# A change to a kernel

A Trainium2 kernel in Tile for eight cores. Each change is traced through the code before it is run; then its result is given, and at the end why.

## The inputs

From the reference program:

~~~python
D_MODEL = 1024
BATCH = 1
SEQ = 256
DEPTH = 2
HEAD_DIM = 64
SB_HEADS = (3 * D_MODEL) // (8 * HEAD_DIM)
FOX_HEADS = (3 * D_MODEL) // (8 * HEAD_DIM)
SB_DIM = SB_HEADS * HEAD_DIM
FOX_DIM = FOX_HEADS * HEAD_DIM
POOL_WINDOWS = (2, 4, 8, 16)
POOL_DIM = D_MODEL // 4
POOL_GROUP = POOL_DIM // len(POOL_WINDOWS)
MIX_DIM = SB_DIM + FOX_DIM + POOL_DIM
SPLIT_POINTS = [SB_DIM, 2 * SB_DIM, 3 * SB_DIM,
                3 * SB_DIM + FOX_DIM, 3 * SB_DIM + 2 * FOX_DIM, 3 * SB_DIM + 3 * FOX_DIM,
                3 * SB_DIM + 3 * FOX_DIM + FOX_HEADS]
C_IN = 3 * SB_DIM + 3 * FOX_DIM + FOX_HEADS + POOL_DIM
Q_BLOCK = 128
MEM_LEN = 256
XA_HEADS = 4
XA_HEAD_DIM = D_MODEL // XA_HEADS
D_FF = ((8 * D_MODEL // 3 + 255) // 256) * 256
N_EXPERTS = 8
TOP_K = 2
MOE_BLOCK = 256
N_DENSE = (DEPTH + 1) // 2
N_MOE = DEPTH // 2
EPS = 1e-6
kernel_name = 'hymba_sb_fox_pool_moe_trunk'
_drawn_inputs = setup_float32
def setup_float32(seed: int = 0) -> dict:
    key = jax.random.key(0)
    ks = jax.random.split(key, 26)
    f32 = jnp.float32
    def nrm(k, shape, fan_in):
        return jax.random.normal(k, shape, f32) * (fan_in ** -0.5)
    def gain(k, shape):
        return 1.0 + 0.05 * jax.random.normal(k, shape, f32)
    return {
        'x': jax.random.normal(ks[0], (BATCH, SEQ, D_MODEL), f32),
        'mem': jax.random.normal(ks[1], (BATCH, MEM_LEN, D_MODEL), f32),
        'mix_norm_pre': gain(ks[2], (DEPTH, D_MODEL)),
        'mix_norm_post': gain(ks[3], (DEPTH, D_MODEL)),
        'w_in': nrm(ks[4], (DEPTH, D_MODEL, C_IN), D_MODEL),
        'b_forget': 2.0 + 0.5 * jax.random.normal(ks[5], (DEPTH, FOX_HEADS), f32),
        'pool_w': nrm(ks[6], (DEPTH, len(POOL_WINDOWS), POOL_GROUP, POOL_GROUP), POOL_GROUP),
        'pool_scale': 1.0 + 0.1 * jax.random.normal(ks[7], (DEPTH, POOL_DIM), f32),
        'w_out': nrm(ks[8], (DEPTH, MIX_DIM, D_MODEL), MIX_DIM),
        'xa_norm_pre': gain(ks[9], (DEPTH, D_MODEL)),
        'xa_norm_post': gain(ks[10], (DEPTH, D_MODEL)),
        'mem_norm': gain(ks[11], (DEPTH, D_MODEL)),
        'xa_wq': nrm(ks[12], (DEPTH, D_MODEL, D_MODEL), D_MODEL),
        'xa_wkv': nrm(ks[13], (DEPTH, D_MODEL, 2 * D_MODEL), D_MODEL),
        'xa_wo': nrm(ks[14], (DEPTH, D_MODEL, D_MODEL), D_MODEL),
        'ffn_norm_pre': gain(ks[15], (DEPTH, D_MODEL)),
        'ffn_norm_post': gain(ks[16], (DEPTH, D_MODEL)),
        'dense_w_gate': nrm(ks[17], (N_DENSE, D_MODEL, D_FF), D_MODEL),
        'dense_w_up': nrm(ks[18], (N_DENSE, D_MODEL, D_FF), D_MODEL),
        'dense_w_down': nrm(ks[19], (N_DENSE, D_FF, D_MODEL), D_FF),
        'router_w': nrm(ks[20], (N_MOE, D_MODEL, N_EXPERTS), D_MODEL),
        'moe_w_gate': nrm(ks[21], (N_MOE, N_EXPERTS, D_MODEL, D_FF), D_MODEL),
        'moe_w_up': nrm(ks[22], (N_MOE, N_EXPERTS, D_MODEL, D_FF), D_MODEL),
        'moe_w_down': nrm(ks[23], (N_MOE, N_EXPERTS, D_FF, D_MODEL), D_FF),
    }
def setup_float32(seed=0):
    import zlib
    import numpy as np
    out = dict(_drawn_inputs(seed))
    spreads = {}
    factors = {}
    for name, (base, spread) in spreads.items():
        noise = np.random.default_rng([zlib.crc32(name.encode()), seed]).standard_normal(out[name].shape)
        drawn = base * np.exp(spread * noise) if base else spread * noise
        out[name] = __import__('jax').numpy.asarray(drawn.astype(out[name].dtype))
    for name, factor in factors.items():
        out[name] = (out[name] * factor).astype(out[name].dtype)
    return out
def setup_inputs():
    return {k: jnp.asarray(v).astype(jnp.bfloat16) for k, v in setup_float32(0).items()}
~~~

## The kernel

This version passes the check below. Parts that the changes do not touch are left out, as marked.

~~~python
import numpy as np
import ml_dtypes
import concourse.bass as bass
from concourse import mybir
A8 = ("core_a", "core_b", "hbm")
H4 = ("core_a", "core_b")
BF = mybir.dt.bfloat16
FA = mybir.dt.float16
F32 = mybir.dt.float32
ALU = mybir.AluOpType
ACTF = mybir.ActivationFunctionType
AX = mybir.AxisListType
GROUPS = [list(range(8))]
D = 1024
# ... lines 15 to 21 stand in the diff
        "pool_w": (None, "hbm", None, None),
        "pool_scale": (None, "hbm"),
        "xa_wq": (None, "hbm", H4),
        "xa_wo": (None, H4, "hbm"),
# ... lines 26 to 40 stand in the diff
    c16[:, 3] = np.where(f > p, NEG, 0.0)
    c16[:, 4] = -(p >= f).astype(np.float32)
# ... lines 43 to 50 stand in the diff
            win = (2, 4, 8, 16)[2 * (c % 2) + g]
            cnt = np.minimum(t + 1, win)
            s = np.arange(256)[:, None]
            b = ((s <= t) & (s > t - win)).astype(np.float32) - (s == t) * cnt
            band[c, :, g, :256] = b[:128]
            band[c, :, g, 256:] = b[128:, 128:]
            pc[c, 64 * g:64 * g + 64, :256] = 1.0 / cnt
        if c < 6:
            pc[c, :, 256 + c] = 1.0
# ... lines 60 to 66 stand in the diff
    nc = tc.nc
    out = outs[0]
    c16_np, band_np, pc_np = _consts()
    c16_d = nc.inline_tensor(c16_np, name="kc16")
    band_d = nc.inline_tensor(band_np, name="kband")
    pc_d = nc.inline_tensor(pc_np, name="kpc")
    V, S, T, G, Q = nc.vector, nc.scalar, nc.tensor, nc.gpsimd, nc.sync
    ET = mybir.EngineType
    def mm(o, l, r, start, stop):
        return T.matmul(o, l, r, start=start, stop=stop, skip_group_check=True)
    gates = []
    def after(inst):
        gates.append(inst)
    def ld(o, i):
        d = Q.dma_start(out=o, in_=i)
        while gates:
            g = gates.pop()
            tc.add_manual_dep(d.ins, g.ins.name, mybir.DependencyInfo(mybir.DependencyClass.Sync, mybir.DependencyReason.DATA), reason="gate")
        return d
    with tc.sbuf_pool(name="cst", bufs=1) as cst, tc.sbuf_pool(name="big", bufs=1) as big, \
            tc.sbuf_pool(name="wk", bufs=1) as wk, tc.psum_pool(name="ps", bufs=8) as pp, \
# ... lines 88 to 101 stand in the diff
        gst = wk.tile([128, 128], BF, name="gst")
# ... lines 103 to 113 stand in the diff
            return wq, wo
        wqo0 = load_wqo(0)
# ... lines 116 to 122 stand in the diff
            ld(wi[:, :, 256:320], w[:, :, bass.ds(pid * 64 + 768 + is6 * 1158 + is7 * 64, 64)])
            ld(wi[:, :, 320:384], w[:, :, bass.ds(pid * 64 + 1920 + is6 * 70 + is7 * 64, 64)])
# ... lines 125 to 151 stand in the diff
            ld(wt[64:128, 0:m], w[384 + 256 * n:384 + 256 * n + 64 * m].rearrange("(r p) d -> p r d", p=64))
            if n == 1:
                ld(wt[:, 2:4], w[768:1024].rearrange("(r p) d -> p r d", p=128))
            return wt
        identh = cst.tile([128, 128], FA, name="identh")
        c32 = cst.tile([128, 6, 128], F32, name="c32")
        epsb = cst.tile([128, 1], F32, name="epsb")
        pw = cst.tile([128, 2, 128], BF, name="pw")
        G.memset(pw[:], 0.0)
        V.memset(epsb[:], EPS)
# ... lines 162 to 168 stand in the diff
                S.activation(ss[:, a:a + 1], ss[:, a:a + 1], ACTF.Exp, scale=-0.5)
                V.tensor_scalar(dst[:, a], src[:, a], ss[:, a:a + 1], None, op0=ALU.mult)
        gain = cst.tile([128, 114], F32, name="gain")
        def gv(nm, l):
            n = NORMS.index(nm)
            return gain[:, 16 * n + 8 * l:16 * n + 8 * l + 8]
        def gb(nm, l, w=32):
            return gv(nm, l).unsqueeze(2).to_broadcast([128, 8, w])
        def trans_gain(src, gname, l, dst):
            for k in range(0, 8, 4):
# ... lines 179 to 182 left out
                for kk in range(4):
                    g1 = gv(gname, l)[:, k + kk:k + kk + 1]
                    if kk % 2:
                        S.activation(dst[:, k + kk], tp[:, kk * 256:kk * 256 + 256], ACTF.Copy, scale=g1)
                    else:
                        V.tensor_scalar(dst[:, k + kk], tp[:, kk * 256:kk * 256 + 256], g1, None, op0=ALU.mult)
                yield
        xn = wk.tile([128, 2, D], FA, tag="xn", name="xn")
        norm_tok(xs, xn)
        gps = ps(BF, 1024)
        T.transpose(gps[:, 0:114], gst[0:114, :], ident[0:114, 0:114])
        V.tensor_copy(gain[:], gps[:, 0:114])
        hn = wk.tile([128, 8, 8, 32], FA, tag="hn", name="hn")
        for _ in trans_gain(xn, "mix_norm_pre", 0, hn[:].rearrange("p k r f -> p k (r f)")):
            pass
        wkv0 = load_wkv(0)
        band = cst.tile([128, 2, 384], BF, name="band")
        ld(band[:], band_d[bass.ds(pid, 1), :, :, :].squeeze(0))
        for g in range(2):
            ld(pw[64 * g:64 * g + 64, :, 64 * g:64 * g + 64], ins["pool_w"][:, g].rearrange("l i o -> i l o"))
        wr0 = load_wout_rows(0)
        rw16 = cst.tile([128, 8, 8], BF, name="rw16")
        ld(rw16[:], ins["router_w"][0].rearrange("(k p) e -> p k e", p=128))
        def rstd_of(sq, n, tag):
            ssp = ps()
            for k in range(8):
                mm(ssp[:, 0:n], ones, sq[:, k], k == 0, k == 7)
            ln = wk.tile([128, n], F32, tag=tag + "ln", name="ln")
            S.activation(ln[:], ssp[:, 0:n], ACTF.Ln, bias=epsb[:])
            rs = wk.tile([128, n], F32, tag=tag + "rs", name="rs")
            S.activation(rs[:], ln[:], ACTF.Exp, scale=-0.5)
            return rs
        def bc8(ap, n=32):
            return ap.unsqueeze(1).to_broadcast([128, 8, n])
        h = cst.tile([128, 8, 32], F32, name="h")
        def post_norm(cps, gname, l):
            sq = wk.tile([128, 8, 32], BF, tag="sq", name="sq")
            S.activation(sq[:], cps, ACTF.Square)
            cg = wk.tile([128, 8, 32], F32, tag="cg", name="cg")
            V.tensor_tensor(cg[:], cps, gb(gname, l), op=ALU.mult)
            rs = rstd_of(sq[:], 32, "n")
            V.tensor_tensor(cg[:], cg[:], bc8(rs[:]), op=ALU.mult)
            V.tensor_tensor(h[:], h[:], cg[:], op=ALU.add)
        def pre_norm(gname, l, dst, dst32=None):
            sq = wk.tile([128, 8, 32], BF, tag="sq", name="sq")
            S.activation(sq[:], h[:], ACTF.Square)
            hg = wk.tile([128, 8, 32], F32, tag="hg", name="hg")
            V.tensor_tensor(hg[:], h[:], gb(gname, l), op=ALU.mult)
            rs = rstd_of(sq[:], 32, "n")
            V.tensor_tensor(dst, hg[:], bc8(rs[:]), op=ALU.mult)
            if dst32 is not None:
                V.tensor_tensor(dst32, hg[:], bc8(rs[:]), op=ALU.mult)
        class Exchange:
            def __init__(self, outs, stream=None):
                self.outs = outs
                with tc.collective(replica_groups=GROUPS, shared_outs=outs, sems=1, stream=stream) as self.cc:
                    self.cc.wait_entry_barrier(synchronizes=outs)
            def go(self, pairs):
                (recv,) = self.cc.sems
                inc = 0
                for o, i, kw in pairs:
                    inc += self.cc.remote_dma_broadcast_einops(o, i, remote_sem=recv, **kw)
                self.cc.wait_inc(recv, inc, acquire=self.outs)
        class GatherHn:
            def __init__(self, kmajor):
                self.hn, self.kmajor = wk.tile([128, 8, 8, 32], FA, tag="hn", name="hn"), kmajor
                self.x = Exchange([self.hn[:]])
            def go(self, src):
                if self.kmajor:
                    self.x.go([(self.hn[:], src, dict(repeat="R p k f -> S p k R f"))])
                else:
                    self.x.go([(self.hn[:].rearrange("p r k f -> p r (k f)"), src.rearrange("p k f -> p (k f)"), dict(repeat="R p f -> S p R f"))])
                return self.hn
        class Reduce:
            def __init__(self, dt):
                self.yg, self.dt = wk.tile([128, 8, 256], dt, tag="yg", name="yg"), dt
                self.x = Exchange([self.yg[:]])
            def go(self, yb):
                self.x.go([(self.yg[:], yb[:].rearrange("p r k f -> p r (k f)"), dict(rearrange="R p S f -> S p R f"))])
            def sum(self):
                cp = ps()
                idn = identh[:] if self.dt == FA else ident
                for r in range(8):
                    i = mm(cp[:, 0:256], idn, self.yg[:, r, :], r == 0, r == 7)
                    if r == 0:
                        after(i)
# ... lines 269 to 276 stand in the diff
        mn = wk.tile([128, 2, D], FA, tag="mn", name="mn")
        MVs = {}
        def fold(l, weights):
            wkv, (wq, wo) = weights
            mnT = wk.tile([128, 8, 256], FA, tag="mnT", name="mnT")
            yield from trans_gain(mn, "mem_norm", l, mnT[:])
            wqT = wk.tile([128, 2, 512], BF, tag="wqT", name="wqT")
            tp = ps(BF, 1024)
# ... lines 285 to 290 left out
            mv = MVs[l] = wk.tile([128, 2048], FA, tag="mv", name="mv")
            def kv(n):
                kp = ps()
                for j in range(2):
                    for k in range(8):
                        mm(kp[:, j * 256:j * 256 + 256], wkv[:, n, k, j * 128:j * 128 + 128], mnT[:, k, :], k == 0, k == 7)
                    yield
                S.activation(kvT[:, n], kp[:].rearrange("p (j f) -> p j f", j=2), ACTF.Copy)
            yield from kv(0)
            for q in range(2):
                mp = ps()
                for k in range(2):
                    for j in range(2):
                        mm(mp[:, k * 256:k * 256 + 256], wqT[:, j, (2 * q + k) * 128:(2 * q + k) * 128 + 128], kvT[:, 0, j, :], j == 0, j == 1)
                S.activation(mv[:, q * 512:q * 512 + 512], mp[:], ACTF.Copy, scale=1.0 / 16)
                yield
            yield from kv(1)
            for m in range(2):
                mp = ps()
                for j in range(2):
                    mm(mp[:], kvT[:, 1, j, m * 128:m * 128 + 128], wo[:, j, :], j == 0, j == 1)
                V.tensor_copy(mv[:, 1024 + m * 512:1024 + m * 512 + 512], mp[:])
                yield
        def mixer(l, hn, wi, fill):
# ... lines 315 to 321 stand in the diff
            S.activation(qk[:, 0], qp[:, 0:256], ACTF.Copy, scale=0.125)
            V.tensor_copy(qk[:, 1], qp[:, 256:512])
            fill[0]()
            vp = ps()
            for a in range(2):
                for k in range(8):
                    mm(vp[:, 256 * a:256 * a + 134], hn[:, k, 128 * a:128 * a + 128], wi[:, k, 256:390], k == 0, k == 7)
            vp = vp[:].rearrange("p (a c) -> p a c", a=2)
            q, kk = qk[:, 0], qk[:, 1]
            zs = ps()
            mm(zs[:, 0:256], kk[0:64, 0:128], q[0:64, :], True, False)
            mm(zs[:, 256:384], kk[0:64, 128:256], q[0:64, 128:256], False, False)
            dz = zs[:, 0:384].rearrange("p (a b) -> p a b", b=128)
            mm(dz[:, 0:3:2, :], ident, negs.unsqueeze(1).to_broadcast([128, 2, 128]), False, False)
            lg = ps()
            mm(lg[:, 0:128], q[64:128, 0:128], kk[64:128, 0:128], True, False)
            mm(lg[:, 128:384], q[64:128, 128:256], kk[64:128, :], False, False)
            dl = lg[:, 0:384].rearrange("p (a b) -> p a b", b=128)
            mm(dl[:, 0:3:2, :], ident, negf.unsqueeze(1).to_broadcast([128, 2, 128]), False, False)
# ... lines 341 to 347 left out
            V.tensor_tensor(ff[:], vp[:, :, 128:134], bfb[:, l, :].unsqueeze(1).to_broadcast([128, 2, 6]), op=ALU.add)
            V.tensor_tensor(ff[:], ff[:], oneh6.unsqueeze(1).to_broadcast([128, 2, 6]), op=ALU.mult)
            V.tensor_reduce(fx[:], ff[:], AX.X, ALU.add)
            S.activation(az[:], zs[:, 0:384], ACTF.Abs)
            S.activation(fa[:], fx[:], ACTF.Abs)
            S.activation(az[:], az[:], ACTF.Exp, scale=-1.0)
            S.activation(fa[:], fa[:], ACTF.Exp, scale=-1.0)
            S.activation(az[:], az[:], ACTF.Ln, bias=1.0)
            S.activation(fa[:], fa[:], ACTF.Ln, bias=1.0)
            S.activation(va[:], vp[:, :, 0:128], ACTF.Copy)
            V.scalar_tensor_tensor(az[:], zs[:, 0:384], 0.0, az[:], op0=ALU.max, op1=ALU.add)
            V.scalar_tensor_tensor(lf[:], fx[:], 0.0, fa[:], op0=ALU.min, op1=ALU.subtract)
            mm(zs[:, 0:256], c32[:, 0], az[:, 0:256], False, False)
            mm(zs[:, 128:256], c32[:, 1], az[:, 256:384], False, False)
            mm(zs[:, 256:384], c32[:, 0], az[:, 256:384], False, True)
            mm(lg[:, 0:384], lf[:, 0:1].to_broadcast([128, 128]), c32[:, 2:5, :], False, False)
            mm(lg[:, 256:384], lf[:, 1:2].to_broadcast([128, 128]), c32[:, 2, :], False, True)
            fill[2]()
            rp = ps()
            for g in range(2):
                o = rp[64 * g:64 * g + 64]
                mm(o[:, 0:256], va[:, 0, 64 * g:64 * g + 64], band[:, g, 0:256], True, False)
                mm(o[:, 128:256], va[:, 1, 64 * g:64 * g + 64], band[:, g, 256:384], False, True)
            wT = wk.tile([128, 384], FA, tag="wT", name="wT")
            S.activation(wT[:], zs[:, 0:384], ACTF.Exp)
# ... lines 373 to 377 left out
            S.activation(pr[:, 0:128], lg[:, 0:128], ACTF.Exp, bias=mx[:, 0:1], accum_out=sm[:, 0:1])
            S.activation(pr[:, 128:384], lg[:, 128:384], ACTF.Exp, bias=mx[:, 1:2], accum_out=sm[:, 1:2])
            rT = wk.tile([128, 256], FA, tag="rT", name="rT")
            V.tensor_tensor(rT[:], rp[:, 0:256], icnt, op=ALU.mult)
            V.reciprocal(sm[:], sm[:])
            pb = wk.tile([128, 384], FA, tag="pb", name="pb")
            V.tensor_scalar(pb[:, 0:128], pr[:, 0:128], sm[:, 0:1], None, op0=ALU.mult)
            V.tensor_scalar(pb[:, 128:384], pr[:, 128:384], sm[:, 1:2], None, op0=ALU.mult)
            fill[3]()
            plp = ps()
            mm(plp[:, 0:256], pw[:, l, :], rT[:], True, True)
            pm = wk.tile([128, 256], F32, tag="pm", name="pm")
            S.activation(pm[:], plp[:, 0:256], ACTF.Copy, scale=psc[:, l:l + 1])
# ... lines 391 to 397 left out
            for g, w in ((0, wT), (1, pT)):
                o = op[64 * g:64 * g + 64]
                mm(o[:, 0:256], va[:, 0, 64 * g:64 * g + 64], w[:, 0:256], True, False)
                mm(o[:, 128:256], va[:, 1, 64 * g:64 * g + 64], w[:, 256:384], False, True)
            oa = wk.tile([128, 8, 32], FA, tag="oa", name="oa")
            V.scalar_tensor_tensor(oa[:].rearrange("p r f -> p (r f)"), op[:, 0:256], maskA, pm[:], op0=ALU.mult, op1=ALU.add)
            fill[5]()
            return oa
        def mix_out_full(l, oa, wts, og, xog):
            xog.go([(og[:], oa[:], dict(rearrange="R p S f -> S p R f"))])
            cp = ps()
            for m in range(8):
                for r in range(8):
                    i = mm(cp[:, 32 * m:32 * m + 32], wts[r // 4][:, r % 4, 128 * m:128 * m + 128], og[:, r, :], r == 0, r == 7)
                    if m == 0 and r == 0:
                        after(i)
            post_norm(cp[:, 0:256].rearrange("p (k f) -> p k f", f=32), "mix_norm_post", l)
        def put_yb(yb, yp, m):
            src = yp[:].rearrange("p (m r f) -> p m r f", m=2, f=32)
            dst = yb[:, :, m:m + 2, :].rearrange("p r m f -> p m r f")
            if m % 4 == 0:
                S.activation(dst, src, ACTF.Copy)
            else:
                V.tensor_copy(dst, src)
        def mix_out_rows(l, oa, wr, red, fill):
            yb = wk.tile([128, 8, 8, 32], FA, tag="yb", name="yb")
            for m in range(0, 8, 2):
                yp = ps()
                for i in range(2):
                    mm(yp[:, 256 * i:256 * i + 256], wr[:, 128 * (m + i):128 * (m + i) + 128], oa[:].rearrange("p r f -> p (r f)"), True, True)
                put_yb(yb, yp, m)
            red.go(yb)
            fill()
            post_norm(red.sum(), "mix_norm_post", l)
# ... lines 432 to 439 stand in the diff
                    mm(lp[32 * hd:32 * hd + 32, 0:256], hx[:, k, :], M[:, 2 * hd + k // 4, k % 4, :], k == 0, k == 7)
            mx = wk.tile([128, 1], F32, tag="xmx", name="xmx")
            V.tensor_reduce(mx[:], lp[:, 0:256], AX.X, ALU.max, negate=True)
            pr = wk.tile([128, 256], F32, tag="xpr", name="xpr")
            sm = wk.tile([128, 1], F32, tag="xsm", name="xsm")
            S.activation(pr[:], lp[:, 0:256], ACTF.Exp, bias=mx[:], accum_out=sm[:])
            V.reciprocal(sm[:], sm[:])
            pb = wk.tile([128, 256], FA, tag="xpb", name="xpb")
            V.tensor_scalar(pb[:], pr[:], sm[:], None, op0=ALU.mult)
# ... lines 449 to 451 left out
                T.transpose(pt[:, 128 * b:128 * b + 128], pb[:, 128 * b:128 * b + 128], identh[:])
            pT = wk.tile([128, 2, 128], FA, tag="xpT", name="xpT")
            V.tensor_copy(pT[:], pt[:, 0:256].rearrange("p (b f) -> p b f", b=2))
            cp = ps()
            for m in range(8):
                for n in range(8):
                    hd, b = n // 2, n % 2
                    mm(cp[:, 32 * m:32 * m + 32], VW[:, 2 * hd + m // 4, b, (m % 4) * 128:(m % 4) * 128 + 128], pT[:, b, 32 * hd:32 * hd + 32], n == 0, n == 7)
# ... lines 460 to 474 stand in the diff
        def dense(l, w, ghn, load_next, fill):
            gw, dn = w
            hx = wk.tile([128, 8, 32], FA, tag="hx", name="hx")
            pre_norm("ffn_norm_pre", l, hx[:])
            S.preload_act_table_set("silu_and_others")
            hn = ghn.go(hx[:])
            red = Reduce(FA)
            fill[0]()
            aT = wk.tile([128, 3, 256], FA, tag="aT", name="aT")
            for j in range(3):
                n = 128 if j < 2 else 96
                gp = ps()
                for u in range(2):
                    for k in range(8):
                        i = mm(gp[0:n, 256 * u:256 * u + 256], gw[u][:, k, 128 * j:128 * j + n], hn[:, :, k, :], k == 0, k == 7)
                        if j + u + k == 0:
                            after(i)
                            load_next()
                silu_mul(gp[0:n, 0:256], gp[0:n, 256:512], aT[0:n, j, :], 256, n)
            S.preload_act_table_set("natural_log_exp_and_others")
            yb = wk.tile([128, 8, 8, 32], FA, tag="yb", name="yb")
            for m in range(0, 8, 2):
                yp = ps()
                for mm_ in range(2):
                    for j in range(3):
                        n = 128 if j < 2 else 96
                        mm(yp[:, 256 * mm_:256 * mm_ + 256], dn[0:n, j, 128 * (m + mm_):128 * (m + mm_) + 128], aT[0:n, j, :], j == 0, j == 2)
                put_yb(yb, yp, m)
# ... lines 503 to 521 stand in the diff
            hx = wk.tile([128, 8, 32], FA, tag="hx", name="hx")
            hx32 = wk.tile([128, 8, 32], F32, tag="hx32", name="hx32")
            pre_norm("ffn_norm_pre", l, hx[:], hx32[:])
            tp = ps(FA, 1024)
            for k in range(8):
                T.transpose(tp[0:32, 128 * k:128 * k + 128], hx[:, k, :], identh[:])
            rp = ps()
            for k in range(8):
                mm(rp[0:32, 0:8], hx32[:, k, :], rw[:, k, :], k == 0, k == 7)
            hxt = wk.tile([32, D], FA, tag="xm", name="hxt")
            S.activation(hxt[:, 0:512], tp[0:32, 0:512], ACTF.Copy)
# ... lines 533 to 538 left out
            V.tensor_scalar(nmx[:], m8[:, 0:1], -1.0, None, op0=ALU.mult)
# ... lines 540 to 543 left out
            S.activation(ex[:], lo[:], ACTF.Exp, bias=nmx[:])
            S.preload_act_table_set("silu_and_others")
            V.tensor_tensor(rep[:], rep[:], lo[:], op=ALU.not_equal)
            gs = wk.tile([32, 1], F32, name="gs")
            V.tensor_tensor(ex[:], ex[:], rep[:], op=ALU.mult)
            V.tensor_reduce(gs[:], ex[:], AX.X, ALU.add)
            V.reciprocal(gs[:], gs[:])
            gt = wk.tile([32, 8], F32, name="gt")
            V.tensor_scalar(gt[:], ex[:], gs[:], None, op0=ALU.mult)
# ... lines 553 to 635 stand in the diff
        G.tensor_copy(c32[:, 1], c16[:, 5])
        G.tensor_copy(c32[:, 2], c16[:, 6])
# ... lines 638 to 645 stand in the diff
        V.tensor_scalar(psc[:], gain[:, 112:114], maskP, None, op0=ALU.mult)
        MV = {}
        nxt = {}
        def steps(gen, n):
            def run():
                for _ in range(n):
                    next(gen, None)
            return run
# ... lines 654 to 658 left out
        norm_tok(mems, mn)
# ... lines 660 to 665 left out
        oa = mixer(0, hn, wi0, [steps(f0, 2), steps(f0, 3), steps(f0, 2), seq(lambda: M0.go(0), steps(f0, 1)), steps(f0, 1), nofill])
        hp = ps(BF, 1024)
        for k in range(8):
            T.transpose(hp[:, 32 * k:32 * k + 32], xm[:, 128 * k:128 * k + 128], ident[0:32, 0:32])
        V.tensor_copy(h[:], hp[:, 0:256].rearrange("p (k f) -> p k f", f=32))
        mix_out_rows(0, oa, wr0, red0, seq(steps(f0, 20), lambda: VW0.go(0)))
        gw.append(load_dense_gu("dense_w_up"))
        dw = gw, load_dense()
        nxt["wi"] = load_win(1)
# ... lines 675 to 678 left out
        def load_next():
            nxt["wts"] = [load_wout(1, 0)]
        dense(0, dw, ghn, load_next, [seq(steps(f1, 3), lambda: M1.go(1)), steps(f1, 20)])
        V.tensor_copy(rw[:], rw16[:])
        ghn = GatherHn(True)
        VW1 = Mem(1)
        nxt["wts"].append(load_wout(1, 1))
        hx = wk.tile([128, 8, 32], FA, tag="hx", name="hx")
        pre_norm("mix_norm_pre", 1, hx[:])
        hn1 = ghn.go(hx[:])
# ... lines 689 to 705 stand in the diff
                T.transpose(tp[0:32, 128 * k:128 * k + 128], h[:, 4 * hf + k, :], c32[:, 5, :])
            V.tensor_copy(ob[:, 512 * hf:512 * hf + 512], tp[0:32, :])
        oall = wk.tile([128, 2, D], BF, tag="yb", name="oall")
        Exchange([oall[:]]).go([(oall[:], ob[:], dict(repeat="R (q a) d -> S (R q) a d", sizes=dict(a=2)))])
        Q.dma_start(out=out[0].rearrange("(p a) d -> p a d", a=2), in_=oall[:])
~~~

## The check

Each version is built for the chip and then run in the instruction-level simulator with its race detector on. The run must end, and the outputs must be finite and agree with the reference within bounds. A version can fail by a data race, a semaphore race, a deadlock, NaN or inf, wrong values, a read of memory that it has not written, or a refusal by the build. The simulator fills memory that was never written with NaN and refuses most reads of bytes that still belong to an earlier tile. Tile gives a tile its slot at its first write; tiles of one tag take their slots in the order in which the code first writes them, while other ready work may be reordered; a deadlock over slots is found when the kernel is built. The race detector takes semaphore waits and drains, with what follows from them, as order. Queue order serves between TensorE's matmuls and transposes, except in the row-tile case below; on another engine it does not order a compute instruction's write after an earlier compute instruction's read, whatever the distance. It also counts as data races, when nothing orders them, two engines on one PSUM bank and 32-partition quadrant, reads included; two matmuls from different row tiles of one tiling mode into one bank and quadrant; and two Pool instructions in which different Q7 cores both read or both write the same 16 partitions, the cores being counted from each operand's start partition. A wait on an engine's compute instruction covers its earlier compute instructions. Most reads of SBUF or PSUM bytes last written under another tensor's name are refused, padding included.

## Change 1, to the kernel above

~~~diff
--- before.py
+++ after.py
@@ -15,7 +15,7 @@
 EPS = 1e-6
 NEG = -1e30
 NFF = 2816
-NRING = 9
+MBLK = 11 * 1024
 NORMS = ["mix_norm_pre", "mix_norm_post", "xa_norm_pre", "xa_norm_post", "mem_norm", "ffn_norm_pre", "ffn_norm_post"]
 def input_shard_spec():
     return {
@@ -26,15 +26,15 @@
         "dense_w_gate": (None, None, A8),
         "dense_w_up": (None, None, A8),
         "dense_w_down": (None, A8, None),
-        "moe_w_gate": (None, A8, None, None),
-        "moe_w_up": (None, A8, None, None),
-        "moe_w_down": (None, A8, None, None),
+        "moe_w_gate": (None, H4, None, "hbm"),
+        "moe_w_up": (None, H4, None, "hbm"),
+        "moe_w_down": (None, H4, "hbm", None),
     }
 def _consts():
     i = np.arange(128)
     p, f = i[:, None], i[None, :]
     ident = (p == f).astype(np.float32)
-    c16 = np.zeros((128, 8, 128), np.float32)
+    c16 = np.zeros((128, 9, 128), np.float32)
     c16[:, 0] = ident
     c16[:, 1] = 1.0 / D
     c16[:, 2] = np.where(p >= f, NEG, 0.0)
@@ -43,8 +43,9 @@
     c16[:, 5] = -1.0
     c16[:, 6] = -(p <= f).astype(np.float32)
     c16[:, 7] = -1.0 - f
+    c16[:, 8] = -129.0 - f
     band = np.zeros((8, 128, 2, 384), np.float32)
-    pc = np.zeros((8, 128, 272), np.float32)
+    pc = np.zeros((8, 128, 280), np.float32)
     t = np.arange(256)
     for c in range(8):
         for g in range(2):
@@ -60,7 +61,8 @@
             pc[c, :, 262] = 1.0
         else:
             pc[c, :, 263] = 1.0
-        pc[c, :, 264 + c] = 1.0
+        pc[c, :, 264 + c // 2 * 2] = 1.0
+        pc[c, :, 273 + c // 2 * 2] = 1.0
     bf = ml_dtypes.bfloat16
     return c16.astype(bf), band.astype(bf), pc
 def kernel(tc, ins, outs):
@@ -88,14 +90,24 @@
             tc.manual_schedule(engines={ET.PE, ET.Activation, ET.DVE, ET.SP, ET.Pool}):
         def ps(dtype=F32, n=512):
             return pp.tile([128, n], dtype, tag="ps", name="ps")
-        def ring():
-            return big.tile([128, 4096], BF, tag="r8", name="r8", bufs=NRING)
+        arena = big.tile([128, 6 * MBLK], BF, name="arena")
+        def at(off, n):
+            return arena[:, off:off + n]
+        GA, UA, DA, GB, UB, DB = [MBLK * i for i in range(6)]
+        LATE = 6 * MBLK - 3 * 8192
+        O_WI = [GA, GB + 4096]
+        O_WKV = [GA + 3120, GB]
+        O_WQO = [GA + 7216, DA + 8704]
+        O_WR = GA + 9264
+        O_DN = [DA, DA + 2816, DA + 5632]
+        O_MEM = [LATE, LATE + 8192]
+        O_WT = LATE + 16384
         def nofill(n=1):
             pass
         S.preload_act_table_set("natural_log_exp_and_others")
-        c16 = cst.tile([128, 8, 128], BF, name="c16")
+        c16 = cst.tile([128, 9, 128], BF, name="c16")
         ld(c16[:], c16_d[:, :, :])
-        xs = wk.tile([128, 2, D], BF, name="xs")
+        xs = wk.tile([128, 2, D], BF, tag="yb", name="xs")
         for a in range(2):
             ld(xs[:, a], ins["x"][0, 128 * a:128 * a + 128])
         ident, ones, negs, negf = c16[:, 0], c16[:, 1], c16[:, 2], c16[:, 3]
@@ -103,11 +115,11 @@
         for n, nm in enumerate(NORMS):
             ld(gst[16 * n:16 * n + 16, :], ins[nm].rearrange("l (k p) -> (l k) p", p=128))
         ld(gst[112:114, :], ins["pool_scale"][:, :])
-        mems = wk.tile([128, 2, D], BF, name="mems")
+        mems = wk.tile([128, 2, D], BF, tag="yg", name="mems")
         for a in range(2):
             ld(mems[:, a], ins["mem"][0, 128 * a:128 * a + 128])
         def load_wqo(l):
-            wqo = big.tile([128, 2048], BF, tag="wqo", name="wqo", bufs=2)
+            wqo = at(O_WQO[l], 2048)
             wq, wo = wqo[:, 0:1024].rearrange("p (k c) -> p k c", k=4), wqo[:, 1024:2048].rearrange("p (k c) -> p k c", k=2)
             ld(wq, ins["xa_wq"][l].rearrange("(k p) c -> p k c", p=128))
             ld(wo, ins["xa_wo"][l].rearrange("(k p) c -> p k c", p=128))
@@ -116,7 +128,7 @@
         pid = nc.sync.partition_id()
         is6, is7 = pid // 6, pid // 7
         def load_win(l):
-            wi = ring()[:, 0:3120].rearrange("p (k c) -> p k c", k=8)
+            wi = at(O_WI[l], 3120).rearrange("p (k c) -> p k c", k=8)
             w = ins["w_in"][l].rearrange("(k p) c -> p k c", p=128)
             for n, seg in enumerate((0, 3, 1, 4)):
                 ld(wi[:, :, 64 * n:64 * n + 64], w[:, :, bass.ds(pid * 64 + seg * 384, 64)])
@@ -125,27 +137,27 @@
             ld(wi[:, :, 384:390], w[:, :, 2304:2310])
             return wi
         wi0 = load_win(0)
-        xm = wk.tile([32, D], BF, name="xm")
+        xm = wk.tile([32, D], BF, tag="xm", name="xm")
         ld(xm[:], ins["x"][0, bass.ds(pid * 32, 32), :])
         bfb = cst.tile([128, 2, 6], BF, name="bfb")
         ld(bfb[:], ins["b_forget"][:, :].partition_broadcast(128))
-        pc = cst.tile([128, 272], F32, name="pc")
+        pc = cst.tile([128, 280], F32, name="pc")
         ld(pc[:], pc_d[bass.ds(pid, 1), :, :].squeeze(0))
-        oneh6, maskA, maskP, oneh8 = pc[:, 256:262], pc[:, 262:263], pc[:, 263:264], pc[:, 264:272]
+        oneh6, maskA, maskP, oneh8 = pc[:, 256:262], pc[:, 262:263], pc[:, 263:264], pc[:, 264:280].rearrange("p (e x) -> p e x", e=2)
         icnt = pc[:, 0:256]
         def load_wkv(l):
-            wkv = ring()[:].rearrange("p (n k c) -> p n k c", n=2, k=8)
+            wkv = at(O_WKV[l], 4096).rearrange("p (n k c) -> p n k c", n=2, k=8)
             w = ins["xa_wkv"][l].rearrange("(k p) c -> p k c", p=128)
             for n in range(2):
                 ld(wkv[:, n], w[:, :, bass.ds((pid // 2) * 256 + n * 1024, 256)])
             return wkv
         def load_wout_rows(l):
-            wr = big.tile([128, D], BF, tag="wr", name="wr")
+            wr = at(O_WR, D)
             ld(wr[0:64], ins["w_out"][l, bass.ds(pid * 64 + is6 * 384 + is7 * 64, 64), :])
             ld(wr[64:128], ins["w_out"][l, bass.ds(pid * 64 + 384 + is6 * 64 + is7 * 64, 64), :])
             return wr
         def load_wout(l, n):
-            wt = ring()[:].rearrange("p (r d) -> p r d", r=4)
+            wt = at(O_WT + 4096 * n, 4096).rearrange("p (r d) -> p r d", r=4)
             w = ins["w_out"][l]
             m = 4 - 2 * n
             ld(wt[0:64, 0:m], w[256 * n:256 * n + 64 * m].rearrange("(r p) d -> p r d", p=64))
@@ -162,7 +174,7 @@
         V.tensor_copy(identh[:], ident)
         def norm_tok(src, dst):
             ss = wk.tile([128, 2], F32, tag="ss", name="ss")
-            junk = wk.tile([128, D], BF, tag="junk", name="junk")
+            junk = wk.tile([128, D], BF, tag="j2", name="junk", bufs=2)
             for a in range(2):
                 S.activation(junk[:], src[:, a], ACTF.Square, accum_out=ss[:, a:a + 1])
                 S.activation(ss[:, a:a + 1], ss[:, a:a + 1], ACTF.Ln, bias=epsb[:], scale=1.0 / D)
@@ -269,8 +281,8 @@
                 return cp[:, 0:256].rearrange("p (k f) -> p k f", f=32)
         class Mem:
             def __init__(self, n):
-                self.n, self.t = n, big.tile([128, 8, 1024], FA, tag="MV%d" % n, name="MV")
-                self.x = Exchange([self.t[:]], "mv%d" % n)
+                self.n, self.t = n, at(O_MEM[n], 8192).bitcast(FA).rearrange("p (r f) -> p r f", r=8)
+                self.x = Exchange([self.t], "mv%d" % n)
             def go(self, l):
                 mv = MVs[l][:, 1024 * self.n:1024 * self.n + 1024]
                 self.x.go([(self.t[:, :, 512 * i:512 * i + 512], mv[:, 512 * i:512 * i + 512], dict(repeat="R p f -> S p R f")) for i in range(2)])
@@ -315,7 +327,9 @@
             hn = hn[:].rearrange("p k r f -> p k (r f)")
             qp = ps()
             for k in range(8):
-                mm(qp[:, 0:256], wi[:, k, 0:128], hn[:, k, :], k == 0, k == 7)
+                i = mm(qp[:, 0:256], wi[:, k, 0:128], hn[:, k, :], k == 0, k == 7)
+                if l == 1 and k == 0:
+                    after(i)
             for k in range(8):
                 mm(qp[:, 256:512], wi[:, k, 128:256], hn[:, k, :], k == 0, k == 7)
             qk = wk.tile([128, 2, 256], FA, tag="qk", name="qk")
@@ -432,8 +446,8 @@
         def cross(l, MV, fill):
             hx = wk.tile([128, 8, 32], FA, tag="hx", name="hx")
             pre_norm("xa_norm_pre", l, hx[:])
-            M = MV[0].t[:].rearrange("p r (k m) -> p r k m", k=4)
-            VW = MV[1].t[:].rearrange("p r (b d) -> p r b d", b=2)
+            M = MV[0].t.rearrange("p r (k m) -> p r k m", k=4)
+            VW = MV[1].t.rearrange("p r (b d) -> p r b d", b=2)
             lp = ps()
             for k in range(8):
                 for hd in range(4):
@@ -460,15 +474,15 @@
             post_norm(cp[:, 0:256].rearrange("p (k f) -> p k f", f=32), "xa_norm_post", l)
             fill(2)
         def silu_mul(gp, up, dst, n, part=128):
-            e = wk.tile([128, n], F32, tag="se", name="se", bufs=3)
+            e = wk.tile([128, n], F32, tag="se", name="se", bufs=2)
             S.activation(e[0:part], gp, ACTF.Silu)
             V.tensor_tensor(dst, e[0:part], up, op=ALU.mult)
         def load_dense_gu(nm):
-            t = ring()[:, 0:2816].rearrange("p (k c) -> p k c", k=8)
+            t = at(O_DN[nm.endswith("up")], 2816).rearrange("p (k c) -> p k c", k=8)
             ld(t, ins[nm][0].rearrange("(k p) c -> p k c", p=128))
             return t
         def load_dense():
-            dn = ring()[:, 0:3072].rearrange("p (j d) -> p j d", j=3)
+            dn = at(O_DN[2], 3072).rearrange("p (j d) -> p j d", j=3)
             ld(dn[:, 0:2, :], ins["dense_w_down"][0, 0:256].rearrange("(j p) d -> p j d", p=128))
             ld(dn[0:96, 2, :], ins["dense_w_down"][0, 256:352])
             return dn
@@ -503,19 +517,19 @@
             red.go(yb)
             fill[1]()
             post_norm(red.sum(), "ffn_norm_post", l)
-        def load_pair(c):
-            t = ring()[:].rearrange("p (u k c) -> p u k c", u=2, k=8)
-            for u, nm in enumerate(("moe_w_gate", "moe_w_up")):
-                ld(t[:, u], ins[nm][0, 0].rearrange("(k p) c -> p k c", p=128)[:, :, 256 * c:256 * c + 256])
-            return t
-        def load_down(c, t):
-            t = t.rearrange("p (j d) -> p j d", d=D)
-            n = 4 if c < 5 else 2
-            for i in range(0, n, 2):
-                r = 512 * c + 128 * i
-                ld(t[:, i:i + 2], ins["moe_w_down"][0, 0, r:r + 256].rearrange("(j p) d -> p j d", p=128))
-            return t
-        def moe(l, pairs, load_rest):
+        class Expert:
+            def __init__(self, e, g, u, d):
+                self.e = e
+                self.gu = [at(o, MBLK).rearrange("p (k c) -> p k c", k=8) for o in (g, u)]
+                self.dn = at(d, MBLK).rearrange("p (j d) -> p j d", j=11)
+            def load_gu(self, c):
+                w = min(384, 1408 - 384 * c)
+                for u, nm in enumerate(("moe_w_gate", "moe_w_up")):
+                    ld(self.gu[u][:, :, 384 * c:384 * c + w], ins[nm][0, self.e].rearrange("(k p) c -> p k c", p=128)[:, :, 384 * c:384 * c + w])
+            def load_dn(self, c):
+                n = min(4, 11 - 4 * c)
+                ld(self.dn[:, 4 * c:4 * c + n], ins["moe_w_down"][0, self.e, 512 * c:512 * c + 128 * n].rearrange("(j p) d -> p j d", p=128))
+        def moe(l, experts, load_rest):
             ht = wk.tile([128, 2, D], FA, tag="xn", name="ht")
             ga = wk.tile([128, 2, 8], F32, name="ga")
             xh = Exchange([ht[:], ga[:]])
@@ -553,83 +567,89 @@
             pat = dict(repeat="R (q a) d -> S (R q) a d", sizes=dict(a=2))
             xh.go([(ht[:], hxt[:], pat), (ga[:], gt[:], pat)])
             red = Reduce(BF)
-            gm = wk.tile([128, 2, 8], F32, name="gm")
-            V.tensor_tensor(gm[:], ga[:], oneh8.unsqueeze(1).to_broadcast([128, 2, 8]), op=ALU.mult)
-            ge = wk.tile([128, 2], F32, name="ge")
+            gm = wk.tile([128, 2, 2, 8], F32, name="gm")
+            V.tensor_tensor(gm[:], ga[:].unsqueeze(1).to_broadcast([128, 2, 2, 8]), oneh8.unsqueeze(2).to_broadcast([128, 2, 2, 8]), op=ALU.mult)
+            ge = wk.tile([128, 2, 2], F32, name="ge")
             V.tensor_reduce(ge[:], gm[:], AX.X, ALU.add)
-            sel = wk.tile([128, 2], BF, name="sel")
+            sel = wk.tile([128, 2, 2], BF, name="sel")
             V.tensor_scalar(sel[:], ge[:], 0.0, None, op0=ALU.is_gt)
             pp = ps()
-            i = mm(pp[:, 0:2], c16[:, 6], sel[:], True, False)
-            mm(pp[:, 1:2], c16[:, 5], sel[:, 0:1], False, False)
-            mm(pp[:, 2:4], c16[:, 5], sel[:], False, True)
+            i = mm(pp[:, 0:4], c16[:, 6], sel[:].rearrange("p e a -> p (e a)"), True, False)
+            mm(pp[:, 0:4].rearrange("p (e a) -> p e a", a=2)[:, :, 1], c16[:, 5], sel[:, :, 0], False, False)
+            mm(pp[:, 4:8], c16[:, 5], sel[:].rearrange("p e a -> p (e a)"), False, True)
             after(i)
-            downs = load_rest()
-            pos = wk.tile([128, 4], F32, name="pos")
-            V.tensor_copy(pos[:], pp[:, 0:4])
-            gf = wk.tile([128, 2], F32, name="gf")
+            load_rest()
+            pos = wk.tile([128, 8], F32, name="pos")
+            V.tensor_copy(pos[:], pp[:, 0:8])
+            gf = wk.tile([128, 2, 2], F32, name="gf")
             V.tensor_copy(gf[:], sel[:])
-            def one_pass(get_pair, get_down, yb, first):
+            def one_pass(n, base, cap):
+                x = experts[n]
                 P = wk.tile([128, 2, 128], FA, tag="P", name="P")
                 for a in range(2):
-                    V.tensor_scalar(P[:, a], slots[:], pos[:, a:a + 1], gf[:, a:a + 1], op0=ALU.is_equal, op1=ALU.mult)
-                xs = wk.tile([128, 8, 128], FA, tag="xsel", name="xsel")
+                    V.tensor_scalar(P[:, a, 0:cap], slots[:, base:base + cap], pos[:, 2 * n + a:2 * n + a + 1], gf[:, n, a:a + 1], op0=ALU.is_equal, op1=ALU.mult)
+                xs = wk.tile([128, 8, 128], FA, tag="xsel", name="xsel", bufs=2)
                 for b in range(2):
                     xp = ps()
+                    xv = xp[:].rearrange("p (k s) -> p k s", k=4)
                     for k in range(4):
                         for a in range(2):
-                            mm(xp[:, 128 * k:128 * k + 128], ht[:, a, 128 * (4 * b + k):128 * (4 * b + k) + 128], P[:, a], k + a == 0, a == 1)
-                    xv = xp[:].rearrange("p (k s) -> p k s", k=4)
-                    S.activation(xs[:, 4 * b:4 * b + 2], xv[:, 0:2], ACTF.Copy)
-                    V.tensor_copy(xs[:, 4 * b + 2:4 * b + 4], xv[:, 2:4])
+                            mm(xv[:, k, 0:cap], ht[:, a, 128 * (4 * b + k):128 * (4 * b + k) + 128], P[:, a, 0:cap], k + a == 0, a == 1)
+                    S.activation(xs[:, 4 * b:4 * b + 2, 0:cap], xv[:, 0:2, 0:cap], ACTF.Copy)
+                    V.tensor_copy(xs[:, 4 * b + 2:4 * b + 4, 0:cap], xv[:, 2:4, 0:cap])
                 PG = wk.tile([128, 2, 128], FA, tag="PG", name="PG")
                 for a in range(2):
-                    V.tensor_scalar(PG[:, a], P[:, a], ge[:, a:a + 1], None, op0=ALU.mult)
-                aT = wk.tile([128, 22, 128], FA, tag="aTm", name="aTm")
-                for c in range(11):
-                    w = get_pair(c)
+                    V.tensor_scalar(PG[:, a].rearrange("p (c s) -> p c s", s=cap), P[:, a, 0:cap].unsqueeze(1).to_broadcast([128, 128 // cap, cap]), ge[:, n, a:a + 1], None, op0=ALU.mult)
+                aT = wk.tile([128, 11, 128], FA, tag="aTm", name="aTm")
+                for j in range(0, 11, 2):
+                    m = min(2, 11 - j)
                     gp = ps()
-                    for i in range(2):
+                    gq = gp[:].rearrange("p (i u s) -> p i u s", i=2, u=2)
+                    for i in range(m):
                         for u in range(2):
                             for k in range(8):
-                                mm(gp[:, 256 * i + 128 * u:256 * i + 128 * u + 128], w[:, u, k, 128 * i:128 * i + 128], xs[:, k], k == 0, k == 7)
-                    gv_ = gp[:].rearrange("p (i u s) -> p i u s", i=2, u=2)
-                    e = wk.tile([128, 2, 128], F32, tag="se", name="se", bufs=3)
-                    S.activation(e[:], gv_[:, :, 0], ACTF.Silu)
-                    V.tensor_tensor(aT[:, 2 * c:2 * c + 2], e[:], gv_[:, :, 1], op=ALU.mult)
-                if first:
-                    S.preload_act_table_set("natural_log_exp_and_others")
+                                mm(gq[:, i, u, 0:cap], x.gu[u][:, k, 128 * (j + i):128 * (j + i) + 128], xs[:, k, 0:cap], k == 0, k == 7)
+                    e = wk.tile([128, 2, 128], F32, tag="se", name="se", bufs=2)
+                    S.activation(e[:, 0:m, 0:cap], gq[:, 0:m, 0, 0:cap], ACTF.Silu)
+                    V.tensor_tensor(aT[:, j:j + m, 0:cap], e[:, 0:m, 0:cap], gq[:, 0:m, 1, 0:cap], op=ALU.mult)
                 pgp = ps(FA, 1024)
                 for a in range(2):
                     T.transpose(pgp[:, 128 * a:128 * a + 128], PG[:, a], identh[:])
-                PGT = wk.tile([128, 128, 2], FA, tag="PGT", name="PGT")
+                PGT = wk.tile([128, 128, 2], FA, tag="PGT", name="PGT", bufs=2)
                 V.tensor_copy(PGT[:].rearrange("s p a -> s a p"), pgp[:, 0:256].rearrange("s (a p) -> s a p", a=2))
                 Y = [ps(), ps()]
-                for j in range(22):
-                    if j % 4 == 0:
-                        w = get_down(j // 4)
-                    for n in range(2):
-                        mm(Y[n][:], aT[:, j], w[:, j % 4, 512 * n:512 * n + 512], j == 0, j == 21)
-                ys = wk.tile([128, D], FA, tag="ys", name="ys")
+                for j in range(11):
+                    o = cap * (j % (128 // cap))
+                    for m in range(2):
+                        mm(Y[m][o:o + cap, :], aT[:, j, 0:cap], x.dn[:, j, 512 * m:512 * m + 512], j < 128 // cap, j >= 11 - 128 // cap)
+                ys = wk.tile([128, D], FA, tag="j2", name="ys", bufs=2)
                 S.activation(ys[:, 0:512], Y[0][:], ACTF.Copy)
                 V.tensor_copy(ys[:, 512:1024], Y[1][:])
+                return ys, PGT
+            def combine(parts, put):
                 for m in range(0, 8, 2):
                     yp = ps()
                     for i in range(2):
-                        mm(yp[:, 256 * i:256 * i + 256], ys[:, 128 * (m + i):128 * (m + i) + 128], PGT[:].rearrange("s p a -> s (p a)"), True, True)
-                    if first:
-                        put_yb(yb, yp, m)
-                    else:
-                        dst = yb[:, :, m:m + 2, :].rearrange("p r m f -> p m r f")
-                        V.tensor_tensor(dst, dst, yp[:].rearrange("p (m r f) -> p m r f", m=2, f=32), op=ALU.add)
+                        for q, (ys, PGT) in enumerate(parts):
+                            mm(yp[:, 256 * i:256 * i + 256], ys[:, 128 * (m + i):128 * (m + i) + 128], PGT[:].rearrange("s p a -> s (p a)"), q == 0, q == len(parts) - 1)
+                    put(yp, m)
             yb = wk.tile([128, 8, 8, 32], BF, tag="yb", name="yb")
-            cnt = wk.tile([1, 1], mybir.dt.int32, name="cnt")
-            V.tensor_scalar(cnt[:], pos[0:1, 2:3], pos[0:1, 3:4], -1.0, op0=ALU.add, op1=ALU.mult)
-            one_pass(lambda c: pairs[c], lambda c: downs[c], yb, True)
-            n = nc.values_load(cnt[:], min_val=0, max_val=256)
-            with tc.If(n > 128):
-                V.tensor_scalar(pos[:, 0:2], pos[:, 0:2], 128.0, None, op0=ALU.add)
-                one_pass(load_pair, lambda c: load_down(c, ring()[:]), yb, False)
+            def add_yb(yp, m):
+                dst = yb[:, :, m:m + 2, :].rearrange("p r m f -> p m r f")
+                V.tensor_tensor(dst, dst, yp[:].rearrange("p (m r f) -> p m r f", m=2, f=32), op=ALU.add)
+            cnt = wk.tile([1, 2], mybir.dt.int32, name="cnt")
+            pn = pos[0:1, 4:8].rearrange("p (e a) -> p e a", a=2)
+            V.scalar_tensor_tensor(cnt[:], pn[:, :, 0], -1.0, pn[:, :, 1], op0=ALU.mult, op1=ALU.subtract)
+            parts = [one_pass(0, 0, 128), one_pass(1, 0, 128)]
+            S.preload_act_table_set("natural_log_exp_and_others")
+            combine(parts, lambda yp, m: put_yb(yb, yp, m))
+            for n in range(2):
+                c = nc.values_load(cnt[:, n:n + 1], min_val=0, max_val=256)
+                with tc.If(c > 128):
+                    combine([one_pass(n, 128, 64)], add_yb)
+                    with tc.If(c > 192):
+                        combine([one_pass(n, 192, 64)], add_yb)
+            S.preload_act_table_set("natural_log_exp_and_others")
             red.go(yb)
             post_norm(red.sum(), "ffn_norm_post", l)
         G.tensor_copy(c32[:, 0], c16[:, 4])
@@ -638,8 +658,8 @@
         G.tensor_copy(c32[:, 3], c16[:, 6])
         G.tensor_copy(c32[:, 4], c16[:, 5])
         G.tensor_copy(c32[:, 5], ident)
-        slots = cst.tile([128, 128], F32, name="slots")
-        G.tensor_copy(slots[:], c16[:, 7])
+        slots = cst.tile([128, 256], F32, name="slots")
+        G.tensor_copy(slots[:].rearrange("p (b s) -> p b s", b=2), c16[:, 7:9])
         rw = cst.tile([128, 8, 8], F32, name="rw")
         psc = cst.tile([128, 2], F32, name="psc")
         MVs = {}
@@ -689,17 +709,21 @@
         og = wk.tile([128, 8, 32], FA, tag="og", name="og")
         xog = Exchange([og[:]])
         VW1.go(1)
-        oa = mixer(1, hn1, nxt["wi"], [nofill] * 6)
+        experts = [Expert(0, GA, UA, DA), Expert(1, GB, UB, DB)]
+        oa = mixer(1, hn1, nxt["wi"], [lambda: [experts[0].load_gu(c) for c in range(2)]] + [nofill] * 5)
         mix_out_full(1, oa, nxt["wts"], og, xog)
-        pairs = [load_pair(c) for c in range(4)]
+        for c in range(2, 4):
+            experts[0].load_gu(c)
+        for c in range(3):
+            experts[0].load_dn(c)
         cross(1, (M1, VW1), nofill)
         def load_rest():
-            for c in range(4, 11):
-                pairs.append(load_pair(c))
-            w = [big.tile([128, 2, 4096], BF, tag="MV%d" % n, name="wd") for n in range(2)]
-            return [load_down(c, w[c // 2][:, c % 2]) for c in range(4)] + [load_down(c, ring()[:]) for c in range(4, 6)]
-        moe(1, pairs, load_rest)
-        ob = wk.tile([32, D], BF, name="ob")
+            for c in range(4):
+                experts[1].load_gu(c)
+            for c in range(3):
+                experts[1].load_dn(c)
+        moe(1, experts, load_rest)
+        ob = wk.tile([32, D], BF, tag="xm", name="ob")
         for hf in range(2):
             tp = ps()
             for k in range(4):
~~~

### Trace

1. Hunks in order.
 - `NRING` goes and `MBLK` = 11264 arrives. MoE weights are sharded by core pair on experts and by `hbm` on D_FF.
 - `c16` gains block 8, `pc` grows to 280 columns, and one-hot columns are set at 264 and 273.
 - Rings, `wqo`, `wr` and the MV tiles become ranges of one `arena` tile.
 - `xs` takes tag `yb`, `mems` takes `yg`, `junk` and `ys` share `j2`, and `ob` takes `xm`.
 - `Mem` uses a bitcast view. `mixer` gains a gate for l == 1. `se` goes to 2 buffers.
 - `Expert`, a new `one_pass(n, base, cap)` and `combine` arrive. `slots` is widened. Nested `tc.If` blocks are added, and loads are issued earlier.

2. Shards. Each core holds two experts and 1408 columns. `264 + c // 2 * 2` is row e=0, expert 2(c//2). `273 + c // 2 * 2` is 272 + 2(c//2) + 1, row e=1. For c = 7 these are 270 and 279, inside 280. `load_wkv` already indexes its H4-style split by `pid // 2`, and `_consts` uses `c % 2` for `hbm`, so the mapping agrees.

3. Arena ranges, in elements. The blocks start at GA 0, UA 11264, DA 22528, GB 33792, UB 45056, DB 56320; the end is 67584. LATE = 43008.
 - Layer 0: wi0 0–3120, wkv0 3120–7216, wqo0 7216–9264, wr 9264–10288.
 - Dense: 22528, 25344, 28160–31232. wqo1: 31232–33280.
 - wkv1 33792–37888, wi1 37888–41008. Mem 43008–51200 and 51200–59392. wt 59392–67584.
 
 No two early ranges overlap. `Mem` needs 8 × 1024 FA = 8192 elements, which fits.

4. Do expert loads overwrite live data? In `mixer(1)`, `load_gu(0..1)` writes GA and UA, whose readers are layer 0's. `load_dn(2)` covers DA+8192 to DA+11264 and so hits wqo1, whose readers are in `fold(1)`, drained by `steps(f1, 20)` earlier in the code. Expert 1 overwrites wi1, Mem and wt only in `load_rest`, after `cross(1, ...)`. All accesses are to one Tile tile, so these write-after-read pairs are traced and receive semaphores.

5. Can a peer's remote write land late in Mem bytes that expert 1 reuses? `go` ends with `wait_inc(recv, inc, acquire=self.outs)`, and `cross` reads those bytes before `load_rest`. A second use of Mem by layer 1 begins with `wait_entry_barrier(synchronizes=outs)`. The line that creates `M1` is left out.

6. Gates. The new `after(i)` in `mixer` is popped by the first `ld` in `fill[0]`, issued later, so the edge points backward. That matmul needs `hn1` and wi1, whose load stands earlier on the queue. The `mix_out_full` gate is taken by `load_gu(2)`, the moe gate by expert 1's first load. No cycle appears.

7. Tags. `xs` (4096 bytes) fits `yb`, and its last printed reader is `norm_tok(xs, xn)`, before any `yb`. `mems` shares `yg` with `Reduce`. Could `red0` start its barrier before `norm_tok(mems, mn)`? The creating line is left out, so nothing printed shows that order. `ob` follows `hxt`, whose exchange read is tracked. `j2` holds junk, junk, then `ys` 0 and 1: both parts live in two slots. `PGT` likewise has two.

8. Ranks. `pp[:, 0:4]` starts with first_mm. The strided a=1 columns add, and 4:8 find clear bits and overwrite, matching the has_written rule in the Trainium skill's PSUM page. Columns are ordered 2e+a, and `pos[:, 2 * n + a...]` matches. `slots` reach −256, exact in bf16. The count is p0·(−1) − p1, positive.

9. `cap` = 128: one matmul set per j, start at j < 1, stop at j = 10. `cap` = 64: o is 0 for even j and 64 for odd. Starts at j = 0 and 1 clear different quadrants, and stops are j = 10 and 9. All row groups are used, so no different row tiles meet. Rows 0–63 and 64–127 hold two partial sums, and `PG` repeats P twice through the broadcast over `128 // cap`, so the combine adds them. No unwritten part is read: P, xs and aT are always cut to 0:cap, and all 128 rows of Y are written.

10. `xv[:, k, 0:cap]` starts only at k + a == 0; the other columns overwrite on cleared bits. In `gq`, each start clears bits after the previous group has finished, and data stays. In `combine`, q = 0 starts and q = 1 adds. For j = 10, m = 1, and only `0:m` is read.

11. Weights. `load_gu(3)` starts at 1152, width 256, total 1408. `load_dn(2)` takes n = 3, total 11 blocks. Every row read was written. The overflow passes cover slots 128–191 and 192–255, under c > 128 and c > 192.

12. New operands. `gm` uses three free dims, as the `yb` add already did. `scalar_tensor_tensor` reads two SBUF inputs on partition 0, the same quadrant. `slots` is one full-width Pool copy.

13. Space. Was: ring 73728 + wqo 8192 + wr 2048 + MV 32768 = 116736 bytes. Now: 135168, up 18432. Savings: xs 4096, mems 4096, ob 2048, se 1024, aTm 2816 = 14080. Additions: xsel 2048, PGT 512, c16 256, slots 512, pc 32 = 3360. Net is about +7.7 KB. The SBUF page gives about 208 KiB usable, 212992 bytes. Constants come to about 11.8 KB. Printed work tiles, without kvT, az, va, pr and pT, come to about 61.2 KB. With the arena that is near 208.2 KB, leaving under 5 KB for those hidden tiles and the small ones. Separate full-size slots for all of them would exceed it by about 2 KB; shared tags would not. The deciding declarations are left out, so a refusal is possible but not shown.

14. Weighing. Index arithmetic, flags, ordering and shapes all close. The riskiest new access is expert 1's load over the Mem range, closed by `acquire=self.outs` and by `load_rest` following `cross`. The remaining doubts are space and the hidden creation of `red0`. The forecast is a pass, with a build refusal for space as the likeliest alternative.

Verdict before the run: it passes the check (chance of passing: 71 in 100).

### Result

The version was refused by the build.

~~~text
ValueError: Not enough space for pool "wk" with 66.875 kb per partition, max_allocated=0 in MemoryType.SB. There was 64.3125 kb per partition left
Pool allocated at kernel.py:89
~~~

## Trying a fix

Step 13 foresaw this: pool "wk" asks 66.875 KB with 64.3125 left, 2.5625 KB (2624 bytes) too much. The arena's 18432 added bytes outweigh the savings. A repair must supply 2624 bytes; moe's `aTm` (2816 bytes) can use the slot of `mnT` (4096), dead after `fold(1)`, keeping every buffer count.

~~~diff
--- before.py
+++ after.py
@@ -601,5 +601,5 @@
                 for a in range(2):
                     V.tensor_scalar(PG[:, a].rearrange("p (c s) -> p c s", s=cap), P[:, a, 0:cap].unsqueeze(1).to_broadcast([128, 128 // cap, cap]), ge[:, n, a:a + 1], None, op0=ALU.mult)
-                aT = wk.tile([128, 11, 128], FA, tag="aTm", name="aTm")
+                aT = wk.tile([128, 11, 128], FA, tag="mnT", name="aTm")
                 for j in range(0, 11, 2):
                     m = min(2, 11 - j)
~~~

The pool falls from 68480 to 65664 bytes against 65856 left, a margin of 192. The last printed reader of `mnT` is `kv(1)` of `fold(1)`, drained in `dense`, so the moe tile waits only for earlier work and reads only what it wrote. The build stopped before any run, so the order of `red0` against `mems` and the overlapping arena ranges remain untested; they are the main risk. Chance of passing: 69 in 100.

The patched version passed the check.

The run confirms that 192 bytes of room are enough and shows no second fault behind the refusal on the paths that it took; the patched version was not run on a chip. The patch cures the fault: the pool needs less. It gives up no printed overlap, since `fold(1)` is drained in `dense`, well before `moe`. The tag `mv`, also 4096 bytes and with its last printed read in `VW1.go(1)`, offers the same room.

## Why change 1 failed

Every pool must fit in what the earlier ones leave; that is the message's rule, and the SBUF page of the Trainium skill puts the usable space at about 208 KiB per partition. Tiles of one tag share the tag's `bufs` slots, each of the largest size. Before the change the smaller rings and MV tiles left 5152 bytes spare; its net growth of 7776 bytes used these up.

On a chip. The build refuses this version, so no program exists and nothing reaches a chip.

The trace in hindsight. Step 13 reached the cause and dropped it. It found "under 5 KB" left for the unprinted tiles, estimated an excess of "about 2 KB" with separate slots, and then let "shared tags would not" stand as a way out. No printed line suggested that sharing; the neighbouring temporaries `xmx`, `xpr`, `xsm`, `xpb` and `xpT` each have their own tag.

The uses settle it further. Even at two bytes an element, `kvT` (2048), `az` (768), `va` (512), `pr` (768) and `pT` (768) come to 4864 bytes, against roughly 4300 left once the printed tiles are added exactly. `az` also multiplies `c32`, an F32 tile, which points to four bytes. The 61.2 KB figure was about 0.5 KB low.

Step 14 then ranked the space doubt below a pass. The net growth of 7.7 KB left out only the 64 bytes by which `gm` grows. The patched version passed, so the arena ranges of steps 3 to 5 hold, and the doubt of step 7 about `red0` and `mems` came to nothing.

To carry over. When a change adds to what the pools hold, as this arena does, and the total comes near 208 KiB per partition, size the undeclared tiles from their uses, give each its own slot unless a shared tag is printed, and treat an excess as the forecast.
